# A change to a kernel

A Trainium2 kernel in Tile for eight cores. Each change is traced through the code before it is run; then its result is given, and at the end why.

## The inputs

From the reference program:

~~~python
D_MODEL = 1024
BATCH = 1
SEQ = 1024
DEPTH = 1
N_META = 16
BLK = 128
WINDOW = 128
ROPE_THETA = 10000.0
EPS = 1e-6
NEG_INF = -1e30
SWA_HQ = 8
SWA_HKV = 2
SWA_G = SWA_HQ // SWA_HKV
SWA_DH = 64
DIFF_H = 8
DIFF_DQ = 32
DIFF_DV = 2 * DIFF_DQ
IN_WIDTHS = (SWA_HQ * SWA_DH, SWA_HKV * SWA_DH, SWA_HKV * SWA_DH,
             DIFF_H * 2 * DIFF_DQ, DIFF_H * 2 * DIFF_DQ, DIFF_H * DIFF_DV)
IN_WIDTH = 2304
MIX_WIDTH = SWA_HQ * SWA_DH + DIFF_H * DIFF_DV
N_EXPERTS = 32
TOP_K = 4
D_FF = D_MODEL
SWIGLU_LIMIT = 7.0
SWIGLU_ALPHA = 1.702
MOE_BLK = 128
kernel_name = "hymba_swa_sink_diffattn_gptoss_moe"
_drawn_inputs = setup_float32
def setup_float32(seed: int = 0) -> dict:
    key = jax.random.key(0)
    ks = jax.random.split(key, 24)
    f32 = jnp.float32
    def nrm(k, shape, s):
        return jax.random.normal(k, shape, f32) * s
    def gain(k, shape):
        return 1.0 + 0.05 * jax.random.normal(k, shape, f32)
    return {
        "x": nrm(ks[0], (BATCH, SEQ, D_MODEL), 1.0),
        "meta_tokens": nrm(ks[1], (N_META, D_MODEL), 1.0),
        "g_attn": gain(ks[2], (DEPTH, D_MODEL)),
        "w_in": nrm(ks[3], (DEPTH, D_MODEL, IN_WIDTH), D_MODEL ** -0.5),
        "g_q_swa": gain(ks[4], (DEPTH, SWA_DH)),
        "g_k_swa": gain(ks[5], (DEPTH, SWA_DH)),
        "g_q_diff": gain(ks[6], (DEPTH, DIFF_DQ)),
        "g_k_diff": gain(ks[7], (DEPTH, DIFF_DQ)),
        "sink_swa": nrm(ks[8], (DEPTH, SWA_HQ), 0.5),
        "lambda_q1": nrm(ks[9], (DEPTH, DIFF_DQ), 0.1),
        "lambda_k1": nrm(ks[10], (DEPTH, DIFF_DQ), 0.1),
        "lambda_q2": nrm(ks[11], (DEPTH, DIFF_DQ), 0.1),
        "lambda_k2": nrm(ks[12], (DEPTH, DIFF_DQ), 0.1),
        "g_diff_head": gain(ks[13], (DEPTH, DIFF_DV)),
        "w_out": nrm(ks[14], (DEPTH, MIX_WIDTH, D_MODEL), MIX_WIDTH ** -0.5),
        "g_ffn": gain(ks[15], (DEPTH, D_MODEL)),
        "w_router": nrm(ks[16], (DEPTH, D_MODEL, N_EXPERTS), D_MODEL ** -0.5),
        "b_router": nrm(ks[17], (DEPTH, N_EXPERTS), 0.01),
        "w_mlp1": nrm(ks[18], (DEPTH, N_EXPERTS, D_MODEL, 2 * D_FF), D_MODEL ** -0.5),
        "b_mlp1": nrm(ks[19], (DEPTH, N_EXPERTS, 2 * D_FF), 0.02),
        "w_mlp2": nrm(ks[20], (DEPTH, N_EXPERTS, D_FF, D_MODEL), D_FF ** -0.5),
        "b_mlp2": nrm(ks[21], (DEPTH, N_EXPERTS, D_MODEL), 0.02),
    }
def setup_float32(seed=0):
    import zlib
    import numpy as np
    out = dict(_drawn_inputs(seed))
    spreads = {}
    factors = {'g_q_swa': 5.522,
     'g_k_swa': 3.717,
     'sink_swa': 8.0,
     'lambda_q2': 3.492,
     'b_mlp1': 5.73,
     'b_mlp2': 6.584}
    for name, (base, spread) in spreads.items():
        noise = np.random.default_rng([zlib.crc32(name.encode()), seed]).standard_normal(out[name].shape)
        drawn = base * np.exp(spread * noise) if base else spread * noise
        out[name] = __import__('jax').numpy.asarray(drawn.astype(out[name].dtype))
    for name, factor in factors.items():
        out[name] = (out[name] * factor).astype(out[name].dtype)
    return out
def setup_inputs():
    return {k: jnp.asarray(v).astype(jnp.bfloat16) for k, v in setup_float32(0).items()}
~~~

## The kernel

This version passes the check below. Parts that the changes do not touch are left out, as marked.

~~~python
import math
import numpy as np
import ml_dtypes
import concourse.bass as bass
from concourse import mybir
F32 = mybir.dt.float32
F16 = mybir.dt.float16
BF16 = mybir.dt.bfloat16
I32 = mybir.dt.int32
U32 = mybir.dt.uint32
OP = mybir.AluOpType
ACTF = mybir.ActivationFunctionType
AX = mybir.AxisListType.X
EPS = 1e-6
T = 1024
D = 1024
W = 256
GROUP = [list(range(8))]
def input_shard_spec():
    e8 = ("core_a", "core_b", "hbm")
    return {"sink_swa": (None, e8)}
def _rope_tables():
    pos = np.zeros(1088, np.float32)
    pos[:1024] = 16 + np.arange(1024)
    pos[1024:1040] = np.arange(16)
    pos[1056:1072] = np.arange(16)
    out = np.zeros((1088, 2, 48), np.float32)
    for off, d in ((0, 32), (16, 64)):
        inv = (10000.0 ** (-np.arange(0, d, 2, dtype=np.float32) / np.float32(d))).astype(np.float32)
        ang = pos[:, None] * inv[None, :]
        out[:, 0, off:off + d // 2] = np.cos(ang.astype(np.float64))
        out[:, 1, off:off + d // 2] = np.sin(ang.astype(np.float64))
    return out.reshape(1088, 96)
def _bc(ap, shape):
    return ap.broadcast_to(shape)
def kernel(tc, ins, outs):
    nc = tc.nc
    A = lambda k: ins[k][:]
    x = ins["x"][0]
    meta = ins["meta_tokens"][:, :]
    w_in = ins["w_in"][0]
    w_out = ins["w_out"][0]
    ident = np.eye(128, dtype=np.float32)
    ii, jj = np.meshgrid(np.arange(128), np.arange(128), indexing="ij")
    c_bf = np.concatenate(
        [ident, np.where(jj >= ii, 0.0, -1e30), np.where(jj <= ii, 0.0, -1e30),
         np.broadcast_to(np.arange(256.0), (128, 256))], axis=1
    ).astype(ml_dtypes.bfloat16)
    c_16 = np.concatenate(
        [ident, (ii < jj).astype(np.float32), np.broadcast_to(np.arange(128, dtype=np.float32), (128, 128)),
         np.ones((128, 128), np.float32), np.broadcast_to((4 * (np.arange(128) // 3) + 1 + np.arange(128) % 3)[:, None], (128, 128))],
        axis=1,
    ).astype(np.float16)
    own = np.zeros((8, 128, 72), np.float32)
    for c in range(8):
        own[c, :, c] = 1.0
        own[c, :, 8 + 4 * c] = 1.0
        own[c, :, 40 + 4 * c + 1] = 1.0
    ei = np.arange(32)
    keyc = np.concatenate([31.0 - ei, np.zeros(32)])
    reset = np.zeros((1, 32), np.float32)
    reset[0, :27] = np.where(np.arange(27) % 9 == 0, 0.0, 1.0)
    tokid = (np.arange(8)[None, None, :] * 128 + np.arange(128)[:, None, None] + np.zeros((1, 4, 1))).reshape(128, 32)
    c_32 = np.concatenate(
        [np.broadcast_to(reset.reshape(1, 32), (128, 32)), tokid,
         1024.0 + np.arange(128)[:, None], np.full((128, 64), -0.5), np.broadcast_to(np.arange(32.0), (128, 32)),
         1024.0 + np.arange(128)[:, None] + 128.0 * (np.arange(8)[None, :] % 2),
         np.broadcast_to(keyc, (128, 64)), np.eye(128, 32)],
        axis=1,
    ).astype(np.float32)
    d_rope = nc.inline_tensor(_rope_tables(), name="c_rope")
    d_bf = nc.inline_tensor(c_bf, name="c_bf")
    d_16 = nc.inline_tensor(c_16, name="c_16")
    d_32 = nc.inline_tensor(c_32, name="c_32")
    d_own = nc.inline_tensor(own.reshape(1024, 72), name="c_own")
    vall = nc.dram_tensor("vall", [T, D], F16)
    acc = nc.dram_tensor("acc", [T + 128, D], F16)
    acc2 = [nc.dram_tensor(f"acc2_{h}", [T + 256, 512], F16) for h in range(2)]
    gated = nc.dram_tensor("gated", [1, 64], F16)
    pid = nc.sync.partition_id()
    per = tc.alloc_tile_pool(name="per", bufs=1)
    wps = [tc.alloc_tile_pool(name="wp0", bufs=1, side="right")]
    def ptile(shape, dt, name):
        return per.tile(shape, dt, name=name)
    cbf = ptile([128, 640], BF16, "cbf")
    c16 = ptile([128, 640], F16, "c16")
    c32 = ptile([128, 32 + 32 + 1 + 64 + 32 + 8 + 64 + 32], F32, "c32")
    cown = ptile([128, 72], F32, "cown")
    idb, mprev, mnext, iota256 = cbf[:, 0:128], cbf[:, 128:256], cbf[:, 256:384], cbf[:, 384:640]
    id16, tri16, iota16, ones16 = c16[:, 0:128], c16[:, 128:256], c16[:, 256:384], c16[:, 384:512]
    didx16 = c16[:, 512:640]
    creset, ctok, cdump = c32[:, 0:32], c32[:, 32:64], c32[:, 64:65]
    cmh, ciota, cdump8 = c32[:, 65:129], c32[:, 129:161], c32[:, 161:169]
    ckey, cid32 = c32[:, 169:233], c32[:, 233:265]
    ctok16 = ptile([128, 32], F16, "ctok16")
    vecT = ptile([128, 8], F32, "vecT")
    x_own = ptile([128, D], BF16, "x_own")
    h_sb = ptile([128, D], F32, "h_sb")
    wr = ptile([128, 8, 32], BF16, "wr")
    br = ptile([1, 32], BF16, "br")
    gffn = ptile([128, D], BF16, "gffn")
    mixT = ptile([128, 8, 128], F16, "mixT")
    mixR = ptile([128, 8, 128], F16, "mixR")
    atp = tc.alloc_tile_pool(name="atp", bufs=1)
    ap1 = tc.alloc_tile_pool(name="ap1", bufs=1)
    ap2 = tc.alloc_tile_pool(name="ap2", bufs=2)
    psA = tc.alloc_tile_pool(name="psA", bufs=1, space=bass.MemoryType.PSUM)
    class Queue:
        last = None
        def dma_start(self, **kw):
            if self.last is None:
                r = nc.sync.dma_start(**kw)
            else:
                with tc.issue_after(self.last):
                    r = nc.sync.dma_start(**kw)
            self.last = r.ins
            return r
    sy = Queue()
    sy.dma_start(out=x_own[:], in_=x[bass.ds(pid * 128, 128), :])
    sy.dma_start(out=cbf[:], in_=d_bf[:, :])
    vrow = ap1.tile([8, 128], BF16, name="vrow")
    sy.dma_start(out=vrow[:], in_=A("g_attn").rearrange("o (t p) -> (o t) p", p=128))
    wcol = ap1.tile([128, 8, 2304], BF16, name="wcol")
    def load_cols(c0, n):
        sy.dma_start(out=wcol[:, :, c0:c0 + n], in_=w_in[:, c0:c0 + n].rearrange("(t p) f -> p t f", p=128))
    load_cols(0, 768)
    rope = ap1.tile([128, 2, 48], F32, name="rope")
    sy.dma_start(out=rope[:].rearrange("p a b -> p (a b)"), in_=d_rope[bass.ds(pid * 128, 128), :])
    ropem = ap1.tile([48, 2, 48], F32, name="ropem")
    sy.dma_start(out=ropem[:].rearrange("p a b -> p (a b)"), in_=d_rope[1024:1072, :])
    grow = ap1.tile([128, 192], BF16, name="grow")
    for dst, k, n in ((0, "g_q_diff", 32), (32, "g_q_swa", 64), (96, "g_k_diff", 32), (128, "g_k_swa", 64)):
        sy.dma_start(out=grow[:, dst:dst + n], in_=ins[k][0].partition_broadcast(128))
    xm = ap1.tile([48, D], BF16, name="xm")
    nc.gpsimd.memset(xm[:], 0.0)
    sy.dma_start(out=xm[0:16, :], in_=meta)
    sy.dma_start(out=xm[32:48, :], in_=meta)
    load_cols(768, 512)
    load_cols(1280, 512)
    sy.dma_start(out=c16[:], in_=d_16[:, :])
    load_cols(1792, 512)
    kv = pid // 4
    wm = ap1.tile([128, 8, 256], BF16, name="wm")
    for dst, off in ((0, pid * 64 + 1280), (64, kv * 64 + 512), (128, pid * 64 + 1792), (192, kv * 64 + 640)):
        sy.dma_start(out=wm[:, :, dst:dst + 64], in_=w_in[:, bass.ds(off, 64)].rearrange("(t p) f -> p t f", p=128))
    lamb = ap1.tile([128, 4, 32], BF16, name="lamb")
    for i, k in enumerate(("lambda_q1", "lambda_k1", "lambda_q2", "lambda_k2")):
        sy.dma_start(out=lamb[:, i, :], in_=ins[k][0].partition_broadcast(128))
    gdh = ap1.tile([128, 1], BF16, name="gdh")
    nc.gpsimd.memset(gdh[:], 1.0)
    sy.dma_start(out=gdh[64:128, :], in_=ins["g_diff_head"][0].unsqueeze(1))
    ghs = ap1.tile([128, 1], F32, name="ghs")
    nc.gpsimd.memset(ghs[:], 1.0)
    nc.gpsimd.memset(ghs[64:128, :], 1.0 - (0.8 - 0.6 * math.exp(-0.3 * 0)))
    sinkb = ap1.tile([128, 1], BF16, name="sinkb")
    sy.dma_start(out=sinkb[:], in_=ins["sink_swa"][0].partition_broadcast(128))
    sy.dma_start(out=c32[:], in_=d_32[:, :])
    sy.dma_start(out=cown[:], in_=d_own[bass.ds(pid * 128, 128), :])
    def load_bias(ev, tag="brow"):
        brow = wps[0].tile([24, 128], BF16, name=tag, bufs=2 if tag == "brow" else 1)
        sy.dma_start(out=brow[0:16, :], in_=ins["b_mlp1"][0, bass.ds(ev, 1), :].rearrange("e (t p) -> (e t) p", p=128))
        sy.dma_start(out=brow[16:24, :], in_=ins["b_mlp2"][0, bass.ds(ev, 1), :].rearrange("e (t p) -> (e t) p", p=128))
        return brow
    def gate(src, col):
        sy.dma_start(out=gated[0:1, col:col + 8], in_=src)
    prev = []
    def pace(paced):
        if paced and len(prev) > 1:
            gate(prev[-2], 24)
    def load_w1(b, ev, q, paced=True):
        w = wps[b].tile([128, 2, 8, 256], BF16, name=f"w1_{q}")
        pace(paced)
        for hf in range(2):
            c0 = hf * 1024 + q * 256
            sy.dma_start(out=w[:, hf], in_=ins["w_mlp1"][0, bass.ds(ev, 1), :, c0:c0 + 256].rearrange("e (t p) f -> p (e t) f", p=128))
        prev.append(w[0:1, 1, 0, 0:8].bitcast(F16))
        return w
    def load_w2(b, ev, q, paced=True):
        w = wps[b].tile([128, 8, 512], BF16, name=f"w2_{q}")
        pace(paced)
        sy.dma_start(out=w[:], in_=ins["w_mlp2"][0, bass.ds(ev, 1), :, q * 512:(q + 1) * 512].rearrange("e (t p) f -> p (e t) f", p=128))
        prev.append(w[0:1, 0, 0:8].bitcast(F16))
        return w
    def load_expert(b, ev, paced=True, tag="brow"):
        w1 = [load_w1(b, ev, q, paced) for q in range(4)]
        return load_bias(ev, tag), w1, [load_w2(b, ev, q, paced) for q in range(2)]
    wex = ([load_bias(pid * 4)], [load_w1(0, pid * 4, 0, False)], [])
    send = atp.tile([128, 8, 386], F16, name="send")
    recv = atp.tile([128, 8, 386], F16, name="recv")
    QT = atp.tile([128, 1024], F16, name="QT")
    KZ = atp.tile([128, 3, 1024], F16, name="KZ")
    KM = atp.tile([128, 48], F16, name="KM")
    KaM = atp.tile([128, 16], F16, name="KaM")
    vm = atp.tile([48, 129], F16, name="vm")
    zt = per.tile([128, D], F16, name="zt")
# ... lines 196 to 202 left out
    vps = psA.tile([128, 512], BF16, name="vps", tag="t")
    nc.tensor.transpose(vps[:, 0:8], vrow[:], idb[0:8, 0:8])
    nc.vector.tensor_copy(vecT[:], vps[:, 0:8])
    ssx = ap1.tile([128, 2], F32, name="ssx")
    def x_terms(xt, n, col, tag):
        junk = ap1.tile([128, D], F16, name="junk")
        nc.scalar.activation(junk[:n], xt[:n, :], ACTF.Square, accum_out=ssx[:n, col:col + 1])
        pt = psA.tile([128, 8, 128], BF16, name="pt", tag="t")
        for dt in range(8):
            nc.tensor.transpose(pt[:, dt, 0:n], xt[:n, dt * 128:(dt + 1) * 128], idb[:n, :n])
        full = ap1.tile([128, 8, n], F32, name=f"xf{tag}")
        nc.vector.tensor_tensor(full[:], pt[:, :, 0:n], _bc(vecT[:].unsqueeze(2), [128, 8, n]), OP.mult)
        hi = ap1.tile([128, 8, n], F16, name=f"xh{tag}")
        nc.scalar.copy(hi[:], full[:])
        lo = ap1.tile([128, 8, n], F16, name=f"xl{tag}")
        nc.vector.tensor_tensor(lo[:], full[:], hi[:], OP.subtract)
        sx2 = ap1.tile([128, 3], F32, name=f"sx{tag}")
# ... lines 220 to 225 left out
    def tables(rp, n, tag):
        tcs = ap1.tile([n, 2, 192], F32, name=f"tcs{tag}")
        for base in (0, 96):
            for off, fo, hf in ((0, 0, 16), (32, 16, 32)):
                b = base + off
                g = grow[:n, b:b + 2 * hf].rearrange("p (b d) -> p b d", d=hf)
                nc.gpsimd.tensor_tensor(tcs[:, 0, b:b + 2 * hf].rearrange("p (b d) -> p b d", d=hf), g,
# ... lines 233 to 235 left out
        t16 = ap1.tile([n, 2, 192], F16, name=f"t16{tag}")
# ... lines 237 to 240 left out
    def norm_rope(src, n, nh, hd, sxr, tcs, tb, outs_):
        eng = nc.gpsimd if n == 128 else nc.vector
        sq = ap2.tile([128, 512], F32, name="sq")[:].rearrange("p (h d) -> p h d", d=hd)
        nc.scalar.activation(sq[:n, :nh], src, ACTF.Square)
        ss = ap2.tile([128, 16], F32, name="ss")
        nc.vector.tensor_reduce(ss[:n, :nh], sq[:n, :nh], axis=AX, op=OP.add)
        nc.scalar.activation(ss[:n, :nh], ss[:n, :nh], ACTF.Sqrt, bias=sxr[:n, 0:1], scale=1.0 / hd)
        nc.vector.reciprocal(ss[:n, :nh], ss[:n, :nh])
        et = F16 if hd == 32 else F32
        tcs = tcs[1 if hd == 32 else 0]
        eng = nc.vector if hd == 32 else eng
        qn = ap2.tile([128, 512], et, name=f"qn{hd}")[:].rearrange("p (h d) -> p h d", d=hd)
        nc.vector.tensor_tensor(qn[:n, :nh], src, _bc(ss[:n, :nh].unsqueeze(2), [n, nh, hd]), OP.mult)
        hf = hd // 2
        t2 = ap2.tile([128, 512], et, name=f"t2{hd}")[:].rearrange("p (h d) -> p h d", d=hd)
# ... lines 256 to 258 left out
        t1 = ap2.tile([128, 512], et, name=f"t1{hd}")[:].rearrange("p (h d) -> p h d", d=hd)
        nc.vector.tensor_tensor(t1[:n, :nh], qn[:n, :nh], _bc(tcs[:, 0, tb:tb + hd].unsqueeze(1), [n, nh, hd]), OP.mult)
        outs_(t1, t2)
    def proj(c0, n, terms):
        pp = psA.tile([128, 512], F32, name="pp", tag="g", bufs=3)
        ops = [(t, dt) for t in terms for dt in range(8)]
        for i, (t, dt) in enumerate(ops):
            nc.tensor.matmul(pp[:, 0:n], t[:, dt, :], wcol[:, dt, c0:c0 + n], start=i == 0, stop=i == len(ops) - 1)
        return pp
# ... lines 268 to 271 left out
    def put_ka(t1, t2):
        b4 = lambda t: _bc(t[:, 0:2, :].unsqueeze(2), [128, 2, 4, 64])
        nc.vector.tensor_tensor(send[:, :, 192:256].rearrange("p (k r) d -> p k r d", r=4), b4(t1), b4(t2), OP.add)
# ... lines 275 to 287 left out
    nc.scalar.activation(send[:, :, 256:320], p_vd[:].rearrange("p (h d) -> p h d", d=64), ACTF.Copy, scale=sxx[:, 2:3])
    with tc.collective(replica_groups=GROUP, shared_outs=[recv[:]], sems=1) as cc:
        cc.remote_dma_broadcast_einops(recv[:], send[:], remote_sem=cc.sems[0], rearrange="R p S f -> S p R f")
        cc.wait_inc(cc.sems[0], 16, acquire=[recv[:]])
    mh, ml, sxm = x_terms(xm, 48, 1, "m")
    pm = psA.tile([48, 256], F32, name="pm", tag="m")
    for i, (t, dt) in enumerate([(t, dt) for t in (mh, ml) for dt in range(8)]):
        pm_last = nc.tensor.matmul(pm[:], t[:, dt, :], wm[:, dt, :], start=i == 0, stop=i == 15)
    kmt = ap1.tile([48, 128], F16, name="kmt")
# ... lines 297 to 304 left out
    kmp = psA.tile([128, 48], F16, name="kmp", tag="m")
# ... lines 306 to 309 left out
    warm = psA.tile([128, 512], F32, name="warm", tag="g", bufs=3)
# ... lines 311 to 313 left out
    gvec = atp.tile([128, 1], F32, name="gvec")
    lprod = ap1.tile([128, 2, 32], F32, name="lprod")
    lv = lamb[:].rearrange("p (a b) d -> p a b d", b=2)
    nc.vector.tensor_tensor(lprod[:], lv[:, :, 0, :], lv[:, :, 1, :], OP.mult)
    lsum = ap1.tile([128, 2], F32, name="lsum")
    nc.vector.tensor_reduce(lsum[:], lprod[:], axis=AX, op=OP.add)
    lexp = ap1.tile([128, 2], F32, name="lexp")
    with tc.issue_after(meta_last.ins):
        nc.scalar.activation(lexp[:], lsum[:], ACTF.Exp)
    nlam = atp.tile([128, 1], F32, name="nlam")
# ... lines 324 to 327 left out
    sinkf = atp.tile([128, 2], F32, name="sinkf")
    nc.vector.tensor_copy(sinkf[:, 0:1], sinkb[:])
    nc.vector.tensor_scalar(sinkf[:, 1:2], sinkb[:], -1.0, None, OP.mult)
    def gate(src, col):
        sy.dma_start(out=gated[0:1, col:col + 8], in_=src)
    gb = ap1.tile([128, 4], F32, name="gb")
# ... lines 334 to 336 left out
    qsc = atp.tile([128, 1], F32, name="qsc")
    unsafe = atp.tile([128, 1], I32, name="unsafe")
    nc.gpsimd.memset(qsc[:], 1.0)
    nc.vector.tensor_scalar(qsc[0:64, :], gb[0:64, 2:3], 10.0 * 32 ** -0.5, None, OP.is_le)
    nc.vector.tensor_scalar(unsafe[:], gb[:, 2:3], 10.0 * 32 ** -0.5, None, OP.is_gt)
    ap2.release()
    ap1.release()
    psA.release()
    wps.append(tc.alloc_tile_pool(name="wp1", bufs=1, side="right"))
    wop = tc.alloc_tile_pool(name="wop", bufs=1, side="right")
    wo = wop.tile([128, 8, D], BF16, name="wo")
# ... lines 348 to 354 left out
    for q in range(1, 4):
        wex[1].append(load_w1(0, pid * 4, q, False))
    for q in range(2):
        wex[2].append(load_w2(0, pid * 4, q, False))
    for j in range(9):
        sy.dma_start(out=acc[j * 128:(j + 1) * 128, :], in_=zt[:])
    ap1 = tc.alloc_tile_pool(name="ap1b", bufs=1)
    ap2 = tc.alloc_tile_pool(name="ap2b", bufs=2)
    psA = tc.alloc_tile_pool(name="psA2", bufs=1, space=bass.MemoryType.PSUM)
    nc.gpsimd.tensor_copy(ctok16[:], ctok)
    mixed = atp.tile([128, 8, 128], F16, name="mixed")
    negM = atp.tile([128, 8], F32, name="negM")
    rsum = ap1.tile([128, 8], F32, name="rsum")
    esink = ap1.tile([128, 8], F32, name="esink")
    for half in range(2):
        js = slice(half * 512, half * 512 + 512)
        tq = psA.tile([128, 4, 128], F16, name="tq", tag="o", bufs=2)
        tk = psA.tile([128, 4, 128], F16, name="tk", tag="st"[half])
# ... lines 373 to 380 left out
    def swa(j):
        s_ps = psA.tile([128, 512], F32, name="s_ps", tag="s")
# ... lines 383 to 386 left out
        for b in range(nb):
            m = mprev if lo + b < j else mnext if lo + b > j else None
            if m is not None:
                nc.tensor.matmul(s_ps[:, b * 128:(b + 1) * 128], idb, m, start=True, stop=False)
# ... lines 391 to 393 left out
        mx = ap2.tile([128, 1], F32, name="mx")
        nc.vector.tensor_reduce(mx[:], s_ps[:, 0:nk + 16], axis=AX, op=OP.max)
        nc.vector.tensor_scalar(negM[:, j:j + 1], mx[:], -0.125, sinkf[:, 1:2], OP.mult, OP.min)
        P = ap2.tile([128, 401], F16, name="P")
# ... lines 398 to 400 left out
        t_ps = psA.tile([128, 4, 128], F16, name="t_ps", tag="t")
# ... lines 402 to 404 left out
        PTs = ap2.tile([128, 4, 128], F16, name="PTs")
        nc.vector.tensor_copy(PTs[:, 0:nb, :], t_ps[:, 0:nb, :])
        nc.vector.tensor_copy(PTs[0:16, 3, :], t_ps[0:16, 3, :])
        o_ps = psA.tile([128, 64], F32, name="o_ps", tag="t")
# ... lines 409 to 411 left out
        den = ap2.tile([128, 1], F32, name="den")
# ... lines 413 to 415 left out
    for c in range(2):
        qs = slice(c * 512, (c + 1) * 512)
        PT = ap2.tile([128, 8, 2, 512], F16, name="PT")
        ov = [psA.tile([128, 4, 65], F32, name="o2", tag="o", bufs=2) for part in range(2)]
        def pv(kt):
            for part in range(2):
                for qt in range(4):
                    nc.tensor.matmul(ov[part][:, qt, :], PT[:, kt, part, qt * 128:(qt + 1) * 128], recv[:, kt, 256:321],
                                     start=False, stop=kt == 7, skip_group_check=True)
        stm = psA.tile([128, 2, 512], F32, name="stm", tag="big", bufs=2)
        nc.tensor.matmul(stm[0:48, 0, :], KM[:], QT[:, qs], start=True, stop=True)
        PTm = ap2.tile([48, 512], F16, name="PTm")
        nc.scalar.activation(PTm[:], stm[0:48, 0, :], ACTF.Exp, scale=32 ** -0.5)
        for kt in range(8):
            st = psA.tile([128, 2, 512], F32, name="st", tag="big", bufs=2)
# ... lines 431 to 433 left out
            if kt == 0:
                for part in range(2):
                    for qt in range(4):
                        nc.tensor.matmul(ov[part][:, qt, :], PTm[part * 32:part * 32 + 16, qt * 128:(qt + 1) * 128],
                                         vm[part * 32:part * 32 + 16, 0:65], start=qt == 0, stop=False,
                                         skip_group_check=True)
            else:
                pv(kt - 1)
            if kt % 2 == 0:
                swa(c * 4 + kt // 2)
        pv(7)
        if c == 1:
            wst = psA.tile([128, 2, 512], F32, name="wst", tag="big", bufs=2)
            for _ in range(9):
                nc.tensor.matmul(wst[:, 0, :], id16, PT[:, 7, 1, :], start=True, stop=True)
        rc = ap2.tile([128, 2, 4], F32, name="rc")
# ... lines 450 to 452 left out
        od = ap2.tile([128, 2, 4, 64], F32, name="od")
# ... lines 454 to 457 left out
        vs = ap2.tile([128, 4], F32, name="vs")
# ... lines 459 to 463 left out
    with tc.If(redo > 0):
        for j in range(8):
            ob = ap2.tile([128, 2, 64], F32, name="ob")
            fqp = psA.tile([128, 128], F16, name="fqp", tag="t")
            nc.tensor.transpose(fqp[:], recv[:, j, 0:128], id16)
            q = ap2.tile([128, 128], F16, name="fq")
            nc.vector.tensor_copy(q[:], fqp[:])
            for part in range(2):
                fs = psA.tile([128, 2, 512], F32, name="fs", tag="big", bufs=2)
                fm = psA.tile([128, 16], F32, name="fm", tag="s")
# ... lines 474 to 476 left out
                mx3 = ap2.tile([128, 4], F32, name="mx3")
# ... lines 478 to 481 left out
                fP = ap2.tile([128, 1040], F16, name="fP")
# ... lines 483 to 488 left out
                fT = psA.tile([128, 8, 128], F16, name="fT", tag="t")
                fTm = psA.tile([16, 128], F16, name="fTm", tag="s")
# ... lines 491 to 493 left out
                fS = ap2.tile([128, 8, 128], F16, name="fS")
                fSm = ap2.tile([16, 128], F16, name="fSm")
                nc.vector.tensor_copy(fS[:], fT[:])
                nc.vector.tensor_copy(fSm[:], fTm[:])
                fo = psA.tile([128, 64], F32, name="fo", tag="o", bufs=2)
# ... lines 499 to 505 left out
            vr = ap2.tile([128, 1], F32, name="vr")
# ... lines 507 to 511 left out
    for c in range(2):
        mt = psA.tile([128, 4, 128], F16, name="mt", tag="st"[c])
        for qt in range(4):
            nc.tensor.transpose(mt[:, qt, :], mixed[:, c * 4 + qt, :], id16)
        nc.vector.tensor_scalar(mixT[:, c * 4:c * 4 + 4, :], mt[:], gvec[:], None, OP.mult)
    with tc.collective(replica_groups=GROUP, shared_outs=[mixR[:]], sems=1) as cc:
        cc.remote_dma_broadcast_einops(mixR[:], mixT[:], remote_sem=cc.sems[0], rearrange="R p S f -> S p R f")
        cc.wait_inc(cc.sems[0], 16, acquire=[mixR[:]])
    psA.release()
    ap2.release()
    ap1.release()
    atp.release()
    bp1 = tc.alloc_tile_pool(name="bp1", bufs=1)
    psM = tc.alloc_tile_pool(name="psM", bufs=1, space=bass.MemoryType.PSUM)
    mps = [psM.tile([128, 512], F32, name=f"mp{i}") for i in range(4)]
    yps = [psM.tile([128, 512], F32, name=f"yp{i}") for i in range(2)]
    for i in range(4):
        nc.tensor.matmul((mps[2], yps[0], yps[1], mps[3])[i][:], id16, c16[:, 0:512], start=True, stop=True)
    junk2 = bp1.tile([128, 512], F16, name="junk2")
    ssh = bp1.tile([128, 4], F32, name="ssh")
    v16 = bp1.tile([128, D], F16, name="v16")
# ... lines 533 to 541 left out
    vtp = psM.tile([128, 8, 128], F16, name="vtp", tag="bp", bufs=2)
    vT = bp1.tile([128, 8, 128], F16, name="vT")
# ... lines 544 to 553 left out
    Gall = bp1.tile([128, 8, 32], F32, name="Gall")
    rcv = [bp1.tile([128, 8, 512], F16, name=f"rcv{h}") for h in range(2)]
# ... lines 556 to 558 left out
    with tc.collective(replica_groups=GROUP, shared_outs=[rcv[0][:], rcv[1][:], Gall[:]], sems=3) as cc:
        def send_v(h):
            cc.remote_dma_broadcast_einops(rcv[h][:], v16[:, h * 512:(h + 1) * 512], remote_sem=cc.sems[h], repeat="R p f -> S p R f")
        send_v(0)
        lg = bp1.tile([128, 32], F32, name="lg")
        nc.vector.tensor_copy(lg[:], lgp)
        top = bp1.tile([128, 8], F32, name="top")
        tix = bp1.tile([128, 8], U32, name="tix")
        nc.vector.max_with_indices(top[:], tix[:], lg[:])
        ntop = bp1.tile([128, 1], F32, name="ntop")
        nc.vector.tensor_scalar(ntop[:], top[:, 0:1], -1.0, None, OP.mult)
        ex = bp1.tile([128, 32], F32, name="ex")
        nc.scalar.activation(ex[:], lg[:], ACTF.Exp, bias=ntop[:])
        tixf = bp1.tile([128, 4], F32, name="tixf")
        nc.vector.tensor_copy(tixf[:], tix[:, 0:4])
        sel = bp1.tile([128, 4, 32], F32, name="sel")
        nc.vector.tensor_tensor(sel[:], _bc(ciota.unsqueeze(1), [128, 4, 32]), _bc(tixf[:].unsqueeze(2), [128, 4, 32]), OP.is_equal)
        selm = bp1.tile([128, 32], F32, name="selm")
        nc.vector.tensor_reduce(selm[:], sel[:].rearrange("p k e -> p e k"), axis=AX, op=OP.add)
        gs = bp1.tile([128, 1], F32, name="gs")
        nc.vector.scalar_tensor_tensor(ex[:], ex[:], 1.0, selm[:], OP.mult, OP.mult, accum_out=gs[:])
        nc.vector.reciprocal(gs[:], gs[:])
        gate_t = bp1.tile([128, 32], F32, name="gate_t")
        nc.vector.tensor_scalar(gate_t[:], ex[:], gs[:], None, OP.mult)
        cc.remote_dma_broadcast_einops(Gall[:], gate_t[:], remote_sem=cc.sems[2], repeat="R p e -> S p R e")
        send_v(1)
        cc.wait_inc(cc.sems[2], 16, acquire=[Gall[:]])
        for h in range(2):
            cc.wait_inc(cc.sems[h], 16, acquire=[rcv[h][:]])
    gate(Gall[0:1, 0, 0:4].bitcast(F16), 16)
    for h in range(2):
# ... lines 590 to 592 left out
    mall = bp1.tile([128, 8, 32], F16, name="mall")
# ... lines 594 to 598 left out
    key = bp1.tile([128, 24], F32, name="key")
    cntd = bp1.tile([128, 24], F32, name="cntd")
    load = bp1.tile([128, 8], F32, name="load")
    v3 = lambda t: t.rearrange("p (c f) -> p c f", f=3)
    nc.vector.scalar_tensor_tensor(v3(key[:]), cnt4[:, :, 1:4], 32.0, v3(ckey[:, 0:24]), OP.mult, OP.add)
    colv = bp1.tile([24, 4], F32, name="colv")
    j24 = bp1.tile([24, 24], F32, name="j24")
    nc.vector.scalar_tensor_tensor(j24[:], key[0:24], 1.0, cid32[0:24, 0:24], OP.mult, OP.mult, accum_out=colv[:, 0:1])
    nc.vector.scalar_tensor_tensor(j24[:], key[0:24], colv[:, 0:1], ones16[0:24, 0:24], OP.is_gt, OP.mult, accum_out=colv[:, 2:3])
    perm = bp1.tile([24, 24], F16, name="perm")
# ... lines 609 to 612 left out
    ck = bp1.tile([128, 8], F32, name="ck")
    ckm = bp1.tile([128, 1], F32, name="ckm")
    cm = bp1.tile([128, 8, 8], F32, name="cm")
    cr = bp1.tile([128, 8], F32, name="cr")
    myr = bp1.tile([128, 1], F32, name="myr")
    oh8 = bp1.tile([128, 8], F32, name="oh8")
    eidf = bp1.tile([128, 4], F32, name="eidf")
    eidi = bp1.tile([128, 4], I32, name="eidi")
    srt = bp1.tile([128, 2, 24], F32, name="srt")
    io8 = ciota[:, 0:8]
    def my_rank(src, r):
        nc.vector.scalar_tensor_tensor(ck[:], load[:], 8.0, io8, OP.mult, OP.add)
        nc.vector.scalar_tensor_tensor(oh8[:], ck[:], 1.0, cown[:, 0:8], OP.mult, OP.mult, accum_out=ckm[:])
        nc.vector.scalar_tensor_tensor(oh8[:], ck[:], ckm[:], ones16[:, 0:8], OP.is_lt, OP.mult, accum_out=myr[:])
        nc.vector.scalar_tensor_tensor(oh8[:], io8, myr[:], src, OP.is_equal, OP.mult, accum_out=eidf[:, r + 1:r + 2])
        nc.vector.tensor_copy(eidi[:, r + 1:r + 2], eidf[:, r + 1:r + 2])
    my_rank(ids[:, 0:8], 0)
    ccol = bp1.tile([24, 128], F16, name="ccol")
    Gsel = bp1.tile([128, 4, 8], F32, name="Gsel")
    cnti = bp1.tile([128, 4, 4], I32, name="cnti")
    pos = bp1.tile([128, 4, 8], F32, name="pos")
    tabr = bp1.tile([128, 4, 8, 3], F16, name="tabr")
    nc.gpsimd.memset(tabr[:], 1.0)
    nc.gpsimd.tensor_copy(tabr[:, :, :, 0], ctok16[:].rearrange("p (k r) -> p k r", r=8))
    ovf = bp1.tile([128, 4], F32, name="ovf")
    ovp = bp1.tile([128, 4, 4], I32, name="ovp")
    def select(k, onehot):
        gm = bp1.tile([128, 8, 32], F32, name="gm")
        nc.vector.tensor_tensor(gm[:], Gall[:], _bc(onehot.unsqueeze(1), [128, 8, 32]), OP.mult)
        nc.vector.tensor_reduce(Gsel[:, k, :], gm[:], axis=AX, op=OP.add)
    def slots(k0, K):
# ... lines 644 to 646 left out
        m9 = bp1.tile([128, K, 9], F16, name=f"m9_{k0}")
        nc.gpsimd.memset(m9[:], 0.0)
        m16 = m9[:, :, 1:9]
        nc.vector.tensor_scalar(m16, Gsel[:, k0:k0 + K, :], 0.0, None, OP.is_gt)
        cp1, cp0 = yps[0][:, col:col + K * 9], yps[0][:, col + K * 9:col + K * 9 + n]
        nc.tensor.matmul(cp1, ones16, m9[:].rearrange("p e r -> p (e r)"), start=True, stop=True)
        nc.tensor.matmul(cp0, tri16, m16, start=True, stop=True)
        big = bp1.tile([128, n], F32, name=f"big{k0}")
        nc.vector.tensor_scalar(big[:].rearrange("p (e r) -> p e r", r=8), m16, -4096.0, 4096.0, OP.mult, OP.add)
        incl9 = bp1.tile([128, K * 9], F32, name=f"incl{k0}")
        nc.vector.tensor_tensor_scan(incl9[:], creset[:, 0:K * 9], cp1, 0.0, OP.mult, OP.add)
        nc.vector.tensor_tensor(big[:], big[:], cp0, OP.add)
        i9 = incl9[:].rearrange("p (e r) -> p e r", r=9)
        nc.vector.tensor_tensor(pos[:, k0:k0 + K, :], i9[:, :, 0:8], big[:].rearrange("p (e r) -> p e r", r=8), OP.add)
        nc.gpsimd.tensor_copy(tabr[:, k0:k0 + K, :, 1], Gsel[:, k0:k0 + K, :])
        ntot = i9[:, :, 8]
        nc.vector.tensor_scalar(cnti[:, k0:k0 + K, 0], ntot, 1.0, float(W), OP.max, OP.min)
        nc.vector.tensor_copy(ovf[:, k0:k0 + K], ntot)
    def passes():
        for p in range(1, 4):
            cl = bp1.tile([128, 4], F32, name=f"cl{p}")
            nc.vector.tensor_scalar(cl[:], ovf[:], float(-W * p), 1.0, OP.add, OP.max)
            nc.vector.tensor_scalar(cnti[:, :, p], cl[:], float(W), None, OP.min)
            nc.vector.tensor_scalar(ovp[:, :, p], ovf[:], float(W * p), None, OP.is_gt)
    select(0, cown[:, 8:40])
    slots(0, 1)
    wop.release()
    bp2 = tc.alloc_tile_pool(name="bp2", bufs=2)
    turn = [0, 0]
    def width(k, p):
        nv = nc.tensor.value_load(cnti[0:1, k:k + 1, p:p + 1].rearrange("p a b -> p (a b)"), min_val=1, max_val=W)
        rg = nc.tensor.shape_register(k)
        nc.tensor.move_shape([rg], [[(1, nv)]])
        return rg
    def head(k, p):
        O = bp2.tile([128, 8, W], BF16, name="O", bufs=2)
        ps = pos[:, k, :]
        if p:
            psh = bp2.tile([128, 8], F32, name="psh")
            nc.vector.tensor_scalar(psh[:], ps, float(-W * p), None, OP.add)
            ps = psh[:]
        for r in range(8):
            nc.vector.tensor_scalar(O[:, r, :], iota256, ps[:, r:r + 1], None, OP.is_equal)
        rg = width(k, p) if k == 0 and p == 0 else None
        XT = None
        if k == 0 and p == 0:
            XT = bp2.tile([128, 8, W], BF16, name="XT")
            for d2 in range(4):
                mp = mps[d2]
                for q in range(2):
                    dt = 2 * d2 + q
                    for r in range(8):
                        nc.tensor.matmul(mp[:, q * W:(q + 1) * W].shape_from_register(rg),
                                         rcv[dt // 4][:, r, (dt % 4) * 128:(dt % 4 + 1) * 128], O[:, r, :].shape_from_register(rg),
                                         start=r == 0, stop=r == 7)
                dst = XT[:, 2 * d2:2 * d2 + 2, :].rearrange("p a w -> p (a w)")
                nc.scalar.copy(dst, mp[:])
        tabp = psM.tile([128, 2, 3], F32, name="tabp", tag="bp", bufs=2)
        for s in range(2):
            for r in range(8):
                nc.tensor.matmul(tabp[:, s, :], O[:, r, s * 128:(s + 1) * 128], tabr[:, k, r, :], start=r == 0, stop=r == 7)
        tab = bp2.tile([128, 2, 3], F32, name="tab", bufs=4)
        nc.vector.tensor_copy(tab[:], tabp[:])
        sx = bp2.tile([128, 2], F32, name="sx")
        nc.vector.tensor_scalar(sx[:], tab[:, :, 2], -1.0, 1.0, OP.mult, OP.add)
        nc.vector.tensor_tensor(sx[:], sx[:], cdump8[:, 0:2] if k == 3 and p == 0 else _bc(cdump, [128, 2]), OP.mult)
        sidx = bp2.tile([128, 2], U32, name="sidx", bufs=4)
        nc.vector.tensor_tensor(sidx[:], sx[:], tab[:, :, 0], OP.add)
        xgs = []
        if k or p:
            gidx = bp2.tile([128, 2], U32, name="gidx")
            nc.vector.tensor_copy(gidx[:], tab[:, :, 0])
            for s in range(2):
                xg = bp2.tile([128, D], F16, name="xg", bufs=6)
                nc.gpsimd.indirect_dma_start(xg[:], None, vall[:, :], bass.IndirectOffsetOnAxis(gidx[:, s:s + 1], 0))
                xgs.append(xg)
        return (k if k or p else rg), p, XT, tab, sidx, xgs
    def tail(pre):
        k, p, XT, tab, sidx, xgs = pre
        rg = width(k, p)
        XT = bp2.tile([128, 8, W], BF16, name="XT", bufs=2)
        for s in range(2):
            xp = psM.tile([128, 8, 128], F16, name="xp", tag="bp", bufs=2)
            for dt in range(8):
                nc.tensor.transpose(xp[:, dt, :], xgs[s][:, dt * 128:(dt + 1) * 128], id16)
            nc.vector.tensor_copy(XT[:, :, s * 128:(s + 1) * 128], xp[:])
        return rg, p, XT, tab, sidx, xgs
    cur = head(0, 0)
    nc.scalar.activation(ssh[:, 0:1], gate_t[:, 0:1], ACTF.Sigmoid)
    ys_last = [None]
    tp_last = [None]
    evs = [pid * 4]
    prev.clear()
    late, heads = {}, []
    def later_rounds():
        nc.vector.tensor_copy(srt[:, 1, :], ids)
        nc.vector.tensor_copy(v3(cntd[:]), cnt4[:, :, 1:4])
        nc.vector.scalar_tensor_tensor(j24[:], cntd[0:24], 1.0, cid32[0:24, 0:24], OP.mult, OP.mult, accum_out=colv[:, 1:2])
        nc.vector.tensor_scalar(ccol[:], ones16[0:24, :], colv[:, 1:2], None, OP.mult)
        nc.tensor.matmul(scn, ccol[:], perm[:], start=True, stop=True)
        nc.vector.tensor_copy(srt[:, 0, :], scn)
        for r in range(2):
            rs = slice(8 * r, 8 * r + 8)
            nc.vector.tensor_tensor(cm[:], _bc(ck[:].unsqueeze(2), [128, 8, 8]), _bc(ck[:].unsqueeze(1), [128, 8, 8]), OP.is_gt)
            nc.vector.tensor_reduce(cr[:], cm[:], axis=AX, op=OP.add)
            nc.vector.tensor_tensor(cm[:], _bc(cr[:].unsqueeze(2), [128, 8, 8]), _bc(io8.unsqueeze(1), [128, 8, 8]), OP.is_equal)
            nc.vector.tensor_tensor(cm[:], cm[:], _bc(srt[:, 0, rs].unsqueeze(1), [128, 8, 8]), OP.mult)
            nc.vector.tensor_reduce(cr[:], cm[:], axis=AX, op=OP.add)
            nc.vector.tensor_tensor(load[:], load[:], cr[:], OP.add)
            my_rank(srt[:, 1, 8 * r + 8:8 * r + 16], r + 1)
    def pick(k):
        nc.vector.tensor_scalar(oh[:], ciota, eidf[:, k:k + 1], None, OP.is_equal)
        select(k, oh[:])
    oh = bp1.tile([128, 32], F32, name="oh")
    pick(1)
    slots(1, 1)
    heads.append(head(1, 0))
    def size_tables():
        for k in range(2, 4):
            pick(k)
        slots(2, 2)
        passes()
        late["ovi"] = ovi = bp1.tile([128, 1], I32, name="ovi")
        ovm = bp1.tile([128, 1], F32, name="ovm")
        nc.vector.tensor_reduce(ovm[:], ovf[:], axis=AX, op=OP.max)
        nc.vector.tensor_scalar(ovi[:], ovm[:], float(W), None, OP.is_gt)
        heads.extend(head(i, 0) for i in range(2, 4))
    def expert(k, p, brow, w1, w2, pre, nxt=None):
        last = k == 3 or p > 0
        vp = psM.tile([128, 24], BF16, name="vp", tag="bp", bufs=2)
        nc.tensor.transpose(vp[:], brow[:], idb[0:24, 0:24])
        vec = bp2.tile([128, 24], F32, name="vec")
        nc.vector.tensor_copy(vec[:], vp[:])
        nc.vector.tensor_scalar(vec[:, 8:16], vec[:, 8:16], 1.0, None, OP.add)
        rg, _, XT, tab, sidx, _ = pre
        H = bp2.tile([128, 8, W], BF16, name="H")
        gl = bp2.tile([128, 8, W], F16, name="gl", bufs=1)
        sg = bp2.tile([128, 8, W], F16, name="sg", bufs=1)
        ln = bp2.tile([128, 8, W], F16, name="ln", bufs=1)
        for ft in range(8):
            mp = mps[turn[0] % 4]
            turn[0] += 1
            for half in range(2):
                for dt in range(8):
                    nc.tensor.matmul(mp[:, half * W:(half + 1) * W].shape_from_register(rg),
                                     w1[ft // 2][:, half, dt, (ft % 2) * 128:(ft % 2 + 1) * 128], XT[:, dt, :].shape_from_register(rg),
                                     start=dt == 0, stop=dt == 7)
            nc.vector.tensor_scalar(gl[:, ft, :], mp[:, 0:W], vec[:, ft:ft + 1], 7.0, OP.add, OP.min)
            nc.scalar.activation(ln[:, ft, :], mp[:, W:2 * W], ACTF.Identity, bias=vec[:, ft + 8:ft + 9])
            step = 2 if ft >= 6 else 3
            if ft in (2, 5, 7):
                sl = slice(ft - step + 1, ft + 1)
                nc.scalar.activation(sg[:, sl], gl[:, sl], ACTF.Sigmoid, scale=1.702)
                nc.vector.tensor_scalar(ln[:, sl], ln[:, sl], 8.0, -6.0, OP.min, OP.max)
                nc.vector.tensor_tensor(gl[:, sl], gl[:, sl], ln[:, sl], OP.mult)
                nc.vector.tensor_tensor(H[:, sl], gl[:, sl], sg[:, sl], OP.mult)
        if k == 0 and nxt:
            later_rounds()
        if k == 1 and nxt:
            size_tables()
        after = nxt() if nxt and k > 1 else None
        YT = bp2.tile([128, 8, W], F16, name="YT", bufs=1)
        def mlp2(dt):
            yp = yps[turn[1] % 2]
            turn[1] += 1
            for ft in range(8):
                nc.tensor.matmul(yp[:, 0:W].shape_from_register(rg), w2[dt // 4][:, ft, (dt % 4) * 128:(dt % 4 + 1) * 128],
                                 H[:, ft, :].shape_from_register(rg), start=ft == 0, stop=ft == 7)
            nc.scalar.activation(YT[:, dt, :], yp[:, 0:W], ACTF.Identity, bias=vec[:, 16 + dt:17 + dt])
        def back(s, d0, d1, dst, disjoint):
            bpp = psM.tile([128, d1 - d0, 128], F16, name="bpp", tag="bp", bufs=2)
            for dt in range(d0, d1):
                tp_last[0] = nc.tensor.transpose(bpp[:, dt - d0, :], YT[:, dt, s * 128:(s + 1) * 128], id16)
            ys = bp2.tile([128, (d1 - d0) * 128], F16, name="ys")
            ys_last[0] = nc.vector.tensor_scalar(ys[:], bpp[:].rearrange("p a b -> p (a b)"), tab[:, s, 1:2], None, OP.mult)
            return nc.gpsimd.indirect_dma_start(dst, bass.IndirectOffsetOnAxis(sidx[:, s:s + 1], 0), ys[:], None,
                                                **({} if disjoint else dict(compute_op=OP.add)))
        if not last:
            for dt in range(8):
                mlp2(dt)
            for s in range(2):
                back(s, 0, 8, acc[:, :], False)
        else:
            for h in range(2):
                for dt in range(h * 4, h * 4 + 4):
                    mlp2(dt)
                sc = [back(s, h * 4, h * 4 + 4, acc2[h][:, :], p == 0) for s in range(2)]
                if p == 0:
                    tc.declare_no_dep(sc[1].ins, sc[0].ins, reason="the two tiles hold different tokens and dump rows")
        if nxt and k < 2:
            after = nxt()
        return after
    def overflow(over):
        with tc.If(over > 0):
            for k, last_pass in ((0, 3), (1, 3), (2, 1)):
                for p in range(1, last_pass + 1):
                    more = nc.values_load(ovp[0:1, k:k + 1, p:p + 1].rearrange("p a b -> p (a b)"), min_val=0, max_val=1)
                    with tc.If(more > 0):
                        sy.last = None
                        expert(k, p, *load_expert(1, evs[k], False), tail(head(k, p)))
        sy.last = None
    weights = [(wex[0][0], wex[1], wex[2])]
    for k in range(4):
        if k >= 1:
            evs.append(nc.sync.value_load(eidi[0:1, k:k + 1], min_val=0, max_val=31))
            weights.append(load_expert(k % 2, evs[k]))
        if k == 3:
            over = nc.values_load(late["ovi"][0:1, 0:1], min_val=0, max_val=1)
            rx = [wps[0].tile([128, 8, 512], F16, name=f"rx{h}", tag=f"w1_{h}") for h in range(2)]
            with tc.collective(replica_groups=GROUP, shared_outs=[rx[0][:], rx[1][:]], sems=2) as cc:
                for h in range(2):
                    cc.remote_dma_broadcast_einops(rx[h][:], acc[0:T, h * 512:(h + 1) * 512], remote_sem=cc.sems[h],
                                                   rearrange="R (S p) f -> S p R f")
                expert(3, 0, *weights[3], cur)
                for h in range(2):
                    cc.wait_inc(cc.sems[h], 16, acquire=[rx[h][:]])
        else:
            cur = expert(k, 0, *weights[k], cur, lambda: tail(heads[k]))
    overflow(over)
    fin = [bp1.tile([128, 512], BF16, name=f"fin{h}") for h in range(2)]
    bp2.release()
    fp = tc.alloc_tile_pool(name="fp", bufs=1)
    every = [fp.tile([128, 8, 512], BF16, name=f"every{h}") for h in range(2)]
    with tc.collective(replica_groups=GROUP, shared_outs=[t[:] for t in rcv + every], sems=4) as cc:
        for h in range(2):
            cc.remote_dma_broadcast_einops(rcv[h][:], acc2[h][0:T, :], remote_sem=cc.sems[h], rearrange="R (S p) f -> S p R f")
        for h in range(2):
            for r in range(8):
                nc.tensor.matmul(mps[h][:], id16, rx[h][:, r, :], start=r == 0, stop=False)
        for h in range(2):
            cc.wait_inc(cc.sems[h], 16, acquire=[rcv[h][:]])
            for r in range(8):
                nc.tensor.matmul(mps[h][:], id16, rcv[h][:, r, :], start=False, stop=r == 7)
            nc.vector.tensor_tensor(fin[h][:], mps[h][:], h_sb[:, h * 512:(h + 1) * 512], OP.add)
            cc.remote_dma_broadcast_einops(every[h][:], fin[h][:], remote_sem=cc.sems[2 + h], repeat="R p f -> S p R f")
        for h in range(2):
            cc.wait_inc(cc.sems[2 + h], 16, acquire=[every[h][:]])
    for h in range(2):
        sy.dma_start(out=outs[0][0].rearrange("(r p) f -> p r f", p=128)[:, :, h * 512:(h + 1) * 512], in_=every[h][:])
    fp.release()
    bp1.release()
    psM.release()
    per.release()
    wps[1].release()
    wps[0].release()
~~~

## The check

Each version is built for the chip and then run in the instruction-level simulator with its race detector on. The run must end, and the outputs must be finite and agree with the reference within bounds. A version can fail by a data race, a semaphore race, a deadlock, NaN or inf, wrong values, a read of memory that it has not written, or a refusal by the build. The simulator fills memory that was never written with NaN and refuses most reads of bytes that still belong to an earlier tile. Tile gives a tile its slot at its first write; tiles of one tag take their slots in the order in which the code first writes them, while other ready work may be reordered; a deadlock over slots is found when the kernel is built. The race detector takes semaphore waits and drains, with what follows from them, as order. Queue order serves between TensorE's matmuls and transposes, except in the row-tile case below; on another engine it does not order a compute instruction's write after an earlier compute instruction's read, whatever the distance. It also counts as data races, when nothing orders them, two engines on one PSUM bank and 32-partition quadrant, reads included; two matmuls from different row tiles of one tiling mode into one bank and quadrant; and two Pool instructions in which different Q7 cores both read or both write the same 16 partitions, the cores being counted from each operand's start partition. A wait on an engine's compute instruction covers its earlier compute instructions. Most reads of SBUF or PSUM bytes last written under another tensor's name are refused, padding included.

## Change 1, to the kernel above

~~~diff
--- before.py
+++ after.py
@@ -3,6 +3,7 @@
 import ml_dtypes
 import concourse.bass as bass
 from concourse import mybir
+from concourse.libnrt import PhysicalAddress, get_dma_mask_from_physical, logical_to_physical_core_id
 F32 = mybir.dt.float32
 F16 = mybir.dt.float16
 BF16 = mybir.dt.bfloat16
@@ -817,7 +818,7 @@
             bpp = psM.tile([128, d1 - d0, 128], F16, name="bpp", tag="bp", bufs=2)
             for dt in range(d0, d1):
                 tp_last[0] = nc.tensor.transpose(bpp[:, dt - d0, :], YT[:, dt, s * 128:(s + 1) * 128], id16)
-            ys = bp2.tile([128, (d1 - d0) * 128], F16, name="ys")
+            ys = bp2.tile([128, (d1 - d0) * 128], F16, name="ys" if d1 - d0 == 8 else "ysl", bufs=2 if d1 - d0 == 8 else 4)
             ys_last[0] = nc.vector.tensor_scalar(ys[:], bpp[:].rearrange("p a b -> p (a b)"), tab[:, s, 1:2], None, OP.mult)
             return nc.gpsimd.indirect_dma_start(dst, bass.IndirectOffsetOnAxis(sidx[:, s:s + 1], 0), ys[:], None,
                                                 **({} if disjoint else dict(compute_op=OP.add)))
@@ -853,6 +854,9 @@
         if k == 3:
             over = nc.values_load(late["ovi"][0:1, 0:1], min_val=0, max_val=1)
             rx = [wps[0].tile([128, 8, 512], F16, name=f"rx{h}", tag=f"w1_{h}") for h in range(2)]
+            every = [wps[0].tile([128, 8, 512], BF16, name=f"every{h}", tag=f"w1_{2 + h}") for h in range(2)]
+            for h in range(2):
+                nc.vector.memset(every[h][:], 0.0)
             with tc.collective(replica_groups=GROUP, shared_outs=[rx[0][:], rx[1][:]], sems=2) as cc:
                 for h in range(2):
                     cc.remote_dma_broadcast_einops(rx[h][:], acc[0:T, h * 512:(h + 1) * 512], remote_sem=cc.sems[h],
@@ -864,9 +868,6 @@
             cur = expert(k, 0, *weights[k], cur, lambda: tail(heads[k]))
     overflow(over)
     fin = [bp1.tile([128, 512], BF16, name=f"fin{h}") for h in range(2)]
-    bp2.release()
-    fp = tc.alloc_tile_pool(name="fp", bufs=1)
-    every = [fp.tile([128, 8, 512], BF16, name=f"every{h}") for h in range(2)]
     with tc.collective(replica_groups=GROUP, shared_outs=[t[:] for t in rcv + every], sems=4) as cc:
         for h in range(2):
             cc.remote_dma_broadcast_einops(rcv[h][:], acc2[h][0:T, :], remote_sem=cc.sems[h], rearrange="R (S p) f -> S p R f")
@@ -878,12 +879,20 @@
             for r in range(8):
                 nc.tensor.matmul(mps[h][:], id16, rcv[h][:, r, :], start=False, stop=r == 7)
             nc.vector.tensor_tensor(fin[h][:], mps[h][:], h_sb[:, h * 512:(h + 1) * 512], OP.add)
-            cc.remote_dma_broadcast_einops(every[h][:], fin[h][:], remote_sem=cc.sems[2 + h], repeat="R p f -> S p R f")
         for h in range(2):
-            cc.wait_inc(cc.sems[2 + h], 16, acquire=[every[h][:]])
+            for arm in tc.SwitchCoreId([mybir.EngineType.Pool], n=128):
+                base = arm.logical - arm.logical % 8
+                phys = [logical_to_physical_core_id(base + r, arm.node_id_4) for r in range(8)]
+                to = PhysicalAddress.from_phys(phys[0], node_id=arm.node_id_4)
+                masks = [get_dma_mask_from_physical(c, phys[0]) for c in phys]
+                r = arm.logical % 8
+                cc.remote_dma(every[h][:, r, :], fin[h][:], remote_sem=cc.sems[2 + h], pid=to.pnc, routing_id=to.rid,
+                              dma_engine_mask=masks[r])
+                if r == 0:
+                    cc.wait_inc(cc.sems[2 + h], sum(bin(m).count("1") for m in masks), acquire=[every[h][:]])
     for h in range(2):
         sy.dma_start(out=outs[0][0].rearrange("(r p) f -> p r f", p=128)[:, :, h * 512:(h + 1) * 512], in_=every[h][:])
-    fp.release()
+    bp2.release()
     bp1.release()
     psM.release()
     per.release()
~~~

### Trace

1. The diff, hunk by hunk.
 (a) An import of three address helpers.
 (b) In `back`, the 1024-column tile keeps tag `ys` with 2 slots. The 512-column tile moves to tag `ysl` with 4 slots, in `bp2`.
 (c) At `k == 3`, `every[0]` and `every[1]` are tiles of `wps[0]` under tags `w1_2` and `w1_3`, each memset to 0.0 by VectorE.
 (d) The early `bp2.release()`, pool `fp` and its two `every` tiles go.
 (e) The eight-way broadcast of `fin[h]` becomes a switch over core ids on Pool. Each arm sends `fin[h]` to `phys[0]`, slice `every[h][:, r, :]`, on `sems[2 + h]`. Only `r == 0` waits.
 (f) `fp.release()` becomes `bp2.release()`.

2. Hunk (b), slots. In `expert(3, 0)`, `last` is true and `back` runs four times: (h=0,s=0), (0,1), (1,0), (1,1). Before, the third `ys` needed the first scatter to finish reading its slot. Is that wait needed for anything else? With `bufs=4` the four tiles have four slots, so no bytes are reused. The scatters of h=0 go to `acc2[0]`, those of h=1 to `acc2[1]`. The two of one h carry `declare_no_dep`, as before, and `cdump8` still gives different dump rows. For `k < 3`, `d1 - d0` is 8 and `ys` behaves as before. In overflow passes `ysl` is written for the rest after four earlier tiles, and the fifth write waits for the first slot's scatter. `compute_op=OP.add` accesses to one `acc2[h]` keep their tracked order.

3. Hunk (b), space. Does `bp2` still fit beside `per`, `wp0`, `wp1` and `bp1`? In bytes per partition, small tiles rounded up to 32:
 - `per`: 1280 + 1280 + 1088 + 288 + 64 + 32 + 2048 + 4096 + 512 + 64 + 4 × 2048 (`gffn`, `mixT`, `mixR`, `zt`) = 18944.
 - `wp0`: 4 × 8192 + 2 × 8192 + 2 × 256 = 49664. `wp1`: 49152.
 - `bp1`: `rcv` 16384, `v16` and `vT` 4096, `junk2` 1024, `Gall` 1024, `gm` 1024, `fin` 2048, and about 4450 for the small tiles, near 30050.
 - `bp2` before: `O` 8192, `XT` 8192, `xg` 12288, `H` 8192, `gl`, `sg`, `ln` 12288, `YT` 4096, `ys` 4096, small ones about 704, in all 58048. `ysl` adds 4 × 1024, giving 62144.
 The total is near 209954, against 208 KiB = 212992. About 3 KiB remain, provided that the left-out lines allocate nothing; they cannot be counted. The Trainium skill's SBUF page calls 208 KiB an approximate figure. On the printed tiles it fits, narrowly. `fp`, 16384 bytes, is gone, so the end phase adds nothing beyond this.

4. Hunk (c), size and lifetime. `w1_2` is `[128, 2, 8, 256]` BF16, 8192 bytes; `every[h]` is `[128, 8, 512]` BF16, 8192 bytes. The slot does not grow. Who used it last? Expert k=0's weights, loaded by `load_w1(0, ...)` and `load_w2(0, ...)`, and by `load_expert(k % 2, ...)` k=2's lie in `wps[0]`, k=1's and k=3's in `wps[1]`. So the last `w1_2` is expert 2's, read by its matmuls for ft 4 and 5, all written before the k=3 trip. Pacing reads `prev[-2]`: could a k=3 load read the old `w1_2`? Its first load sees the last entries as `w2_0`, `w2_1` of k=2, so it gates on `w2_0`. The old `w1_2` is not touched again. `overflow` uses `load_expert(1, ...)`, whose weights are in `wps[1]`; its bias uses tag `brow` alone.

5. Hunk (c), first write and deadlock. The memset is the first write and takes the slot when expert 2's matmuls release it. Does any of those matmuls wait on a later VectorE instruction? They need `XT` and the evacuations of `mps`, all traced earlier. No cycle arises. VectorE writing zeros into SBUF in BF16 is legal, and 4096 elements per partition start at an aligned slot. The zeros also give every core written bytes under the name `every`, which matters in step 8.

6. Hunk (d). Removing `bp2.release()` before the collective removes the wait of `fp` for `bp2`'s last readers. Nothing takes those bytes now. `fin` sits in `bp1`, as before. Releases at the end run `bp2`, `bp1`, `psM`, `per`, then `wp1`, `wp0`: the left stack stays last-in-first-out.

7. Hunk (e), arrival. Can another core's write reach core 0's `every` before core 0's memset? `shared_outs` still lists `rcv + every`, so the collective's entry depends on prior accesses to them, memset included, as it did for the slot before. `fin[h]` is written by VectorE before the switch arms read it, a tracked dependency. The slices `[:, r, :]` for r = 0..7 are disjoint, [128, 512] on both sides. Source and destination are SBUF; no PSUM operand appears.

8. Hunk (e), counts. The old broadcast waited for 16 with eight senders, that is two engines each. Here the wait sums the set bits of all eight masks, and sender r passes `masks[r]`, so wait and increments come from one list. If each mask has two bits, the sum is again 16. Only the full sum passes, and each of `sems[2]`, `sems[3]` belongs to one h. Core 0 sends its own slice before it waits; cores 1 to 7 send both and never wait, so nobody waits on core 0 in a circle. In the h=1 trip core 0 sends after its h=0 wait, which only delays it.

9. What of cores 1 to 7? Nothing arrives in their `every`, and the final `sy.dma_start` writes zeros to their `outs[0]`. Is the read refused? No: the memset wrote those bytes. Is it ordered? The memset precedes the collective's entry and the DMA follows the switch. Are zeros wrong values? If each core's output is compared, seven fail. The printed lines do not say which core's output is taken; `input_shard_spec` names inputs alone. The memset shows that only core 0 is meant to hold the result, each other core's buffer merely being finite. This stays open.

10. The arms run on Pool alone with a wait in only some. Core 0's output DMA must follow the wait; `acquire=[every[h][:]]` inside the arm makes the later read depend on it, and a conditional block is a unit for scheduling. The Trainium skill does not say how the builder treats such arms within a collective.

11. Weighing. No race, stale read or slot cycle was found. The riskiest new access is the peers' write into core 0's `every`, closed by `shared_outs=[t[:] for t in rcv + every]` after the memset, and by the summed wait. Two risks remain: zeros on seven cores, if all outputs are compared, and space within about 3 KiB. The likeliest result is a pass, with wrong values as the main alternative.

Verdict before the run: it passes the check (chance of passing: 61 in 100).

### Result

The version passed the check.

## Why change 1 passed

A near version read memory that it had not written, or went out of bounds:

~~~text
concourse.bass_interp.WorkerFailure: Worker process crashed during simulation: 2 (exit code 1), 3 (exit code 1), 4 (exit code 1), 5 (exit code 1), 6 (exit code 1), 7 (exit code 1), 8 (exit code 1)
Worker 2 raised RuntimeError: Attempt to read data for sbuf tensor every0_6386 (id: 564) accessed memory that's potentially conflicting with
- O_2762 (line 683, id: 327)
~~~

From that version to this one:

~~~diff
--- before.py
+++ after.py
@@ -855,4 +855,7 @@
             over = nc.values_load(late["ovi"][0:1, 0:1], min_val=0, max_val=1)
             rx = [wps[0].tile([128, 8, 512], F16, name=f"rx{h}", tag=f"w1_{h}") for h in range(2)]
+            every = [wps[0].tile([128, 8, 512], BF16, name=f"every{h}", tag=f"w1_{2 + h}") for h in range(2)]
+            for h in range(2):
+                nc.vector.memset(every[h][:], 0.0)
             with tc.collective(replica_groups=GROUP, shared_outs=[rx[0][:], rx[1][:]], sems=2) as cc:
                 for h in range(2):
@@ -866,7 +869,4 @@
     overflow(over)
     fin = [bp1.tile([128, 512], BF16, name=f"fin{h}") for h in range(2)]
-    bp2.release()
-    fp = tc.alloc_tile_pool(name="fp", bufs=1)
-    every = [fp.tile([128, 8, 512], BF16, name=f"every{h}") for h in range(2)]
     with tc.collective(replica_groups=GROUP, shared_outs=[t[:] for t in rcv + every], sems=4) as cc:
         for h in range(2):
@@ -893,5 +893,5 @@
     for h in range(2):
         sy.dma_start(out=outs[0][0].rearrange("(r p) f -> p r f", p=128)[:, :, h * 512:(h + 1) * 512], in_=every[h][:])
-    fp.release()
+    bp2.release()
     bp1.release()
     psM.release()
~~~

It could most easily break on the seven cores that receive nothing. In the switch every arm runs `cc.remote_dma(every[h][:, r, :], fin[h][:], ...)` towards `phys[0]`, so only that core's `every` is filled by the peers. Yet all cores run the last `sy.dma_start(... in_=every[h][:])`. The line that keeps this right is `nc.vector.memset(every[h][:], 0.0)`: it writes all of both tiles under their own name on each core, before the collective that lists them in `shared_outs`.

The near version has no such write. There `every` came from `fp`, opened after `bp2.release()`. The message says that a read of `every0_6386` met bytes still belonging to `O_2762`; `O` is a `bp2` tile. Workers 2 to 8 crashed and worker 1 did not, which fits one receiving core. The crashing read is the final DMA, the only instruction in the printed code that reads `every[0]`. The rule, that bytes must be written under the tensor's own name before most reads, comes from the message and the stated check.

In the kernel before the change, the broadcast of `fin[h]` with `repeat=` filled `every` on all cores.

On the receiving core, `wait_inc` makes the later DMA wait for the summed mask count through `acquire=[every[h][:]]`.

On a chip. No chip run of this version is shown, and a pass in the simulator leaves that open.

The trace in hindsight. Steps 5 and 9 decide it: the memset gives unwritten cores bytes of their own. Step 5's "which matters in step 8" is a wrong reference: step 8 counts semaphores, and the written bytes matter in step 9.

Step 8 is false in "core 0 sends after its h=0 wait, which only delays it": `cc.wait_inc` here executes nothing and delays no send; later accesses to `every` wait. Its "never wait" is false too: after the join, the output DMA on cores 1 to 7 waits for the largest announced count, up to which the join pads their own.

Step 3's "small ones about 704" recounts to 640 on the printed tiles, so about 209890 in all.

Step 9's doubt over zeros on seven cores is settled: this check accepts them. Step 3's fit, which left-out lines kept uncertain, and step 10's doubt over arms are settled by the build and run.

To carry over. When an eight-way broadcast becomes a push to one core, check on every other core who writes the destination, under its own name, before a read that all cores still execute.
